# A change to a kernel

A Trainium2 kernel in raw Bass. Each change is traced through the code before it is run; then its result is given, and at the end why.

## The inputs

From the reference program:

~~~python
D_MODEL = 1024
BATCH = 1
SEQ = 256
DEPTH = 2
M_HEADS = 4
M_HEAD_DIM = 128
M_WIDTH = M_HEADS * M_HEAD_DIM
M_CONV = 4
M_CHUNK = 128
M_INIT = -1e30
ROPE_DIM = 64
ROPE_THETA = 10000.0
S_HEADS = 8
S_HEAD_DIM = ROPE_DIM
S_WIDTH = S_HEADS * S_HEAD_DIM
S_KV_RANK = 256
IDX_HEADS = 4
IDX_DIM = ROPE_DIM
IDX_TOPK_MAX = 256
S_QBLOCK = 64
DA_HEADS = 4
DA_HEAD_DIM = ROPE_DIM
DA_V_DIM = 2 * DA_HEAD_DIM
DA_WIDTH = DA_HEADS * DA_V_DIM
DA_QBLOCK = 128
N_BRANCH = 3
BRANCH_WIDTH = 512
FF_DIM = ((8 * D_MODEL + 3 * 256 - 1) // (3 * 256)) * 256
EPS = 1e-6
_SEG_SIZES = (
    2 * M_WIDTH,
    M_WIDTH,
    M_WIDTH,
    2 * M_HEADS,
    S_WIDTH,
    S_KV_RANK,
    IDX_HEADS * IDX_DIM,
    IDX_DIM,
    IDX_HEADS,
    2 * DA_HEADS * DA_HEAD_DIM,
    2 * DA_HEADS * DA_HEAD_DIM,
    DA_WIDTH,
    N_BRANCH * D_MODEL,
)
IN_COLS = sum(_SEG_SIZES)
RET_HEADS = 4
RET_QK_DIM = D_MODEL // RET_HEADS
RET_V_DIM = 2 * RET_QK_DIM
RET_V_TOTAL = RET_HEADS * RET_V_DIM
def setup_inputs(seed=0):
    out = dict(first_inputs(seed))
    for name, value in second_inputs(seed + 1).items():
        if name != "x":
            out[name + "_2"] = value
    return out
def setup_inputs(seed=0):
    import zlib
    import numpy as np
    out = dict(_drawn_inputs(seed))
    spreads = {}
    factors = {'b_gate': 2.691,
     'dsa_kv_norm_g': 3.349,
     'dsa_q_norm_g': 3.19,
     'dsa_k_norm_g': 8.0,
     'norm_ffn0_2': 3.4,
     'norm_final_2': 22.844,
     'norm_mix0_2': 4.488,
     'norm_mix1_2': 8.0,
     'norm_ffn1_2': 64.0}
    for name, (base, spread) in spreads.items():
        noise = np.random.default_rng([zlib.crc32(name.encode()), seed]).standard_normal(out[name].shape)
        drawn = base * np.exp(spread * noise) if base else spread * noise
        out[name] = __import__('jax').numpy.asarray(drawn.astype(out[name].dtype))
    for name, factor in factors.items():
        out[name] = (out[name] * factor).astype(out[name].dtype)
    return out
~~~

## The kernel

This version passes the check below. Parts that the changes do not touch are left out, as marked.

~~~python
import math
from contextlib import ExitStack
import numpy as np
import concourse.bass as bass
from concourse import mybir
F32 = mybir.dt.float32
F32R = mybir.dt.float32r
I32 = mybir.dt.int32
ALU = mybir.AluOpType
ACT = mybir.ActivationFunctionType
AX = mybir.AxisListType
P = 128
D = 1024
KT = D // P
SEQ = 256
TT = SEQ // P
DEPTH = 2
HALF = 512
EPS = 1e-6
NEG = -1e30
TAKEN = -3e38
M_HEADS, M_DH = 4, 128
S_HEADS, HD = 8, 64
KV_RANK = 256
IDX_HEADS = 4
TOPK = 64
DA_HEADS = 4
C_QK, C_V, C_O, C_IF = 0, 1024, 1536, 2048
C_SQ, C_CKV, C_IQ, C_IK, C_IW, C_DQ, C_DK, C_DV, C_G = 2056, 2568, 2824, 3080, 3144, 3148, 3660, 4172, 4684
IN_COLS = 7756
FF1 = 2816
RH = 4
D_FF = 3584
NE = 8
UNIT = 2048
RING = 6
SPLITS = 4
# ... lines 38 to 44 stand in the diff
PARAMS = 6
TABLE_LOADS = 2
GROUPS = D_FF // HALF
EXPERT_SPLIT = NE * 6 * GROUPS
ZW = IN_COLS - C_O + 4
ZF = TT * ZW
K_C2, K_S2, K_ID = 0, 128, 256
K_DIAG = K_ID + P
K_CMT = K_DIAG + P
K_UT = K_CMT + 384
K_ONE = K_UT + P
K_IOTA = K_ONE + P
K_TRI = K_IOTA + 256
K_COLS = K_TRI + NE * NE
K_COSR, K_SINR, K_DECAY = 0, 256, 512
K2_COLS = K_DECAY + RH * 384
G_MIX, G_FFN, G_CB, G_CW, G_MN, G_KV, G_DO = 0, 16, 32, 48, 112, 120, 124
G_MIX0, G_FFN0, G_MIX1, G_FFN1, G_CW2 = 126, 134, 142, 150, 158
G_ROWS = 182
class Signal:
    def __init__(self, name, sem):
        self.name, self.sem = name, sem
        self.marked, self.seen = 0, {}
    def tick(self, n=1):
        self.marked += n
        return n
class Engine:
    def __init__(self, eng, name, points):
        self.eng, self.name = eng, name
        self.points, self.at_point = points, {}
    def next(self, sig, n=1):
# ... lines 76 to 82 left out
def build(nc, a, out, token_rows, expert_rows):
    ctx = ExitStack()
    with ctx:
# ... lines 86 to 96 left out
        x = sb("x_resid", [P, TT, D])
# ... lines 98 to 110 left out
        fin_g = ybuf[:, K2_COLS:K2_COLS + D]
# ... lines 112 to 139 left out
        xs = sb("xs", [P, TT, D])
        xnT = sb("xnT", [P, KT, SEQ])
        kv = xs
        xn = ybuf[:, 0:TT * D].rearrange("p (t d) -> p t d", t=TT)
# ... lines 144 to 176 left out
        ffn_row = overlay("expert_norm_row", 20 * K, [P, D])
# ... lines 178 to 193 left out
        high_places = {
            "A1": both_tiles(C_G), "A2": both_tiles(C_G + D), "E": both_tiles(C_IF), "D": both_tiles(C_DQ),
            "B": overlay("probs_high", at_pbuf + 4 * 3 * HALF, [P, UNIT], F32R),
            "Y": ybuf_tmp_high[:, 0:UNIT],
            "H": overlay("heads_high0", at_heads, [P, UNIT], F32R),
            "G": overlay("heads_high1", at_heads + 4 * UNIT, [P, UNIT], F32R),
        }
        xs_high = both_tiles(C_G + 2 * D).rearrange("p t (k s) -> p t k s", s=SEQ)
        kv_parts = overlay("kv_parts", at_pbuf, [P, 2, 2, SEQ], F32R)
        y_parts[2][1] = overlay("branch_low", at_tile + at_gates + 4 * 2 * D, [P, 4, SEQ], F32R)
        rope_cos = tmp[:, 2, :].rearrange("p (a t d) -> p a t d", a=4, t=TT)
        rope_sin = tmp[:, 3, :].rearrange("p (a t d) -> p a t d", a=4, t=TT)
        bank = [ctx.enter_context(nc.psum_tensor(f"bank{i}", [P, HALF], F32)) for i in range(8)]
# ... lines 207 to 218 left out
        zeros = table2[:, 0:D]
        def gathered(c, tt):
            return table2[:, tt * D:(tt + 1) * D] if c else xs[:, tt, :]
# ... lines 222 to 322 left out
        def column_place(unit, k=1, width=UNIT):
            chunk, i = unit
            p = high_places[COLUMNS[chunk].split()[i]]
# ... lines 326 to 328 left out
        def gate_column(br):
            return C_G + br // 2 * D
# ... lines 331 to 351 left out
        def _(eng):
# ... lines 353 to 362 left out
            open_banks = set()
# ... lines 364 to 392 left out
            def take_column(shape, chunk):
                n = issued[0]
                issued[0] += 1
                i = column_unit[chunk] = column_unit.get(chunk, -1) + 1
                name = COLUMNS[chunk].split()[i]
                column_free.append(place_read.get(name, []) + place_free.pop(name, []))
                k, width = shape
                unit_of_column.append((n, shape, (chunk, i)))
# ... lines 401 to 403 left out
                return [v.rearrange("p t (k c) -> p t k c", c=width) for v in (column_place((chunk, i), k, width), low)]
# ... lines 405 to 413 left out
            def fill(pool):
                i = turn.get(pool, 0)
                while pool[i % len(pool)] in open_banks:
# ... lines 417 to 421 left out
            def hand(ins, b, who):
                sig, banks = (for_act, act_banks) if who == "act" else (for_dve, dve_banks)
                ins.then_inc(sig.sem, sig.tick())
                banks.append(b)
                last[b] = [(act_freed if who == "act" else dve_freed, sig.marked)]
# ... lines 427 to 517 left out
            def feature_split_first(who):
                b = [fill(ALL) for _ in range(2)]
                open_banks.update(b)
# ... lines 521 to 534 left out
                open_banks.difference_update(b)
            def chunk_split(who, after_first=None):
                b = [fill(ALL) for _ in range(TT)]
                open_banks.update(b)
# ... lines 539 to 552 left out
                open_banks.difference_update(b)
# ... lines 554 to 578 left out
                            if k == ntile - 1:
                                hand(ins, bs[2 * h + tt], "dve")
                                point("x")
                        if (h, k) == (1, ntile - 2):
                            half_done(ins)
                    half_added[h] = for_dve.marked
                half_done(sig=for_dve)
                point(name)
                for start in LOW:
                    if bs[2] not in (LOW * 2)[start:start + 2] and bs[3] not in (LOW * 2)[start:start + 2]:
                        turn[LOW] = start
            def xnT_wait():
                eng.wait_ge(act_freed.sem, pe.point("xnT", act_freed))
                eng.wait_ge(dve_freed.sem, pe.point("xnT", dve_freed))
            def xn_tile(k, tt):
                return xnT[:, k, tt * P:(tt + 1) * P]
            def chunk_tiles(n, bias=None):
                views = [take((4, n)), take((4, n))]
                for tt in range(TT):
                    b = fill(ALL)
                    if bias is not None:
                        mm(bank[b][:, 0:n], bias_row[:, bias:bias + 1].broadcast_to([P, P]), bias_parts[:, 0:n], True, False)
                    for k in range(KT):
                        ins = mm(bank[b][:, 0:n], xn_tile(k, tt), views[k // 4][:, k % 4, :],
                                 k == 0 and bias is None, k == KT - 1)
                    hand(ins, b, "act")
                    if tt == TT - 1:
                        read_by(for_act, 2)
                    yield
            def chunk(n):
                for _ in chunk_tiles(n):
# ... lines 610 to 616 stand in the diff
                    if bias is not None and u == 0:
                        for tt in range(TT):
                            mm(bank[b[tt]][:, 0:n], bias_row[:, bias:bias + 1].broadcast_to([P, P]), bias_parts[:, 0:n],
                               True, False)
                    w = take_column((4, n), chunk)
                    ins = []
                    for tt in range(TT):
                        c = slice(tt * P, (tt + 1) * P)
# ... lines 625 to 631 stand in the diff
                        columns_done(used, 1)
                    else:
                        hand(ins[3], b[0], "act")
                        hand(ins[7], b[1], "act")
                        open_banks.difference_update(b)
                        columns_done(for_act, 1)
                    yield
            def split_feature_major(who):
                w = [take_column((4, 512), "qk") for _ in range(2)]
                for fp in range(2):
                    b = fill(ALL)
                    for f in range(2):
                        for k in range(KT):
                            c = (2 * fp + f) * P
                            ins = mm3(bank[b][:, f * SEQ:(f + 1) * SEQ], lambda i: row(w[k // 4][i], k % 4)[:, c:c + P],
                                      lambda i: mix_part(i, k), k == 0, k == KT - 1)
                    hand(ins, b, who)
                    point("qk")
                columns_done(for_act, 2)
            def feature_major(who, first):
                views = []
                b = [fill(LOW) for _ in range(2)]
                open_banks.update(b)
                for tt in (1, 0):
                    for fp in range(2):
                        if tt == 1:
                            views.append(take((KT, 256)))
                        for f in range(2):
                            c = f * P
                            o = bank[b[fp]][:, f * SEQ + tt * P:f * SEQ + (tt + 1) * P]
                            for k in range(KT):
                                if (fp, f) == (0, 0) and k % 4 == 0:
                                    eng.wait_ge(dve_freed.sem, pe.point("xnT half", dve_freed))
                                ins = mm(o, views[fp][:, k, c:c + P], xn_tile(k, tt), k == 0, k == KT - 1)
                            if first and (tt, fp, f) == (1, 0, 1):
                                turn_loaded(0)
                            if (tt, fp, f) == (1, 1, 0):
# ... lines 669 to 672 left out
                open_banks.difference_update(b)
                read_by(for_act if who == "act" else for_dve, 2)
            def tiles(body, big):
# ... lines 676 to 681 left out
            def gate_or_up(n, who, big=None, between=None, after_unit=None):
                b = [fill(LOW), fill(LOW)]
                shape = (4, 512) if n == 512 else (8, 256)
                for first in range(0, KT, shape[0]):
# ... lines 686 to 698 left out
                    if between is not None and first == 0:
                        body(1)
                        between()
                        ins = body(0)
                    else:
                        ins = tiles(body, big)
# ... lines 705 to 713 left out
            def turn_hidden(n, big=None, pool=LOW):
# ... lines 715 to 719 left out
                ins = tiles(body, big)
# ... lines 721 to 729 left out
            def down_split(n, first, ends, big=None, units=(0, 1)):
                eng.wait_ge(hidden_low.sem, hidden_at[0])
                for u in units[:n // 256]:
# ... lines 733 to 739 left out
                    ins = tiles(body, big)
# ... lines 741 to 750 left out
            def down_halves(big):
                eng.wait_ge(hidden_low.sem, hidden_at[0])
                w = []
                for h in range(2):
                    for u in range(2):
# ... lines 756 to 762 left out
                        ins = tiles(body, big)
# ... lines 764 to 817 left out
            def ffn(groups, by_half):
                for i, (_, n) in enumerate(groups):
                    if i > 1:
                        turn_hidden(groups[i - 1][1])
                        hidden_at[0] = hidden_low.marked
                    gate_or_up(n, "act", between=None if i else lambda: turn_residual(1),
                               after_unit=(lambda: turn_first(groups[0][1])) if i == 1 else None)
                    gate_or_up(n, "dve")
                    if i == 1:
                        for b in HIGH:
                            free_bank(b)
                    if 0 < i < len(groups) - 1:
                        down_split(groups[i - 1][1], i == 1, False)
                n, n_last = groups[-2][1], groups[-1][1]
                down_split(n, False, False, units=(0,))
                turn_hidden(n_last)
                if n_last == 256:
                    (down_by_half if by_half else down_by_tile)([(n, 1, False), (n_last, 0, True)])
                else:
                    down_split(n, False, False, units=(1,))
                    down_by_half([(n_last, 0, True), (n_last, 1, True)])
            eng.wait_ge(ident_loaded.sem, pe.next(ident_loaded, 16))
            def layer(li):
                if li == 0:
                    turn_loaded(1)
                    tile_row(1)
                place_read.clear()
                column_unit.clear()
                low_in[0] = xs_low.rearrange("p (t k) s -> p t k s", t=TT)
                feature_major("act", li == 0)
                split_feature_major("act")
                def columns(z_chunk, name):
                    if name in COLUMNS:
                        for _ in split_chunk(z_chunk[1], name):
                            pass
# ... lines 853 to 861 stand in the diff
                eng.wait_ge(kvn_dve.sem, pe.next(kvn_dve))
                transposes(lambda i: yb[:, i % 2, (i // 2) * P:(i // 2 + 1) * P], 4, "act")
                point("ckvT")
                give_low(last_bank[0])
                kv_ready = x_low.marked
                columns(z_if_sq, "sq")
                eng.wait_ge(rope_dve.sem, pe.next(rope_dve))
                transposes(lambda i: zc(i % 2, C_IQ + (i // 2) * P, P), 4, "act")
                transposes(lambda i: work[:, i * P:(i + 1) * P], 2, "act")
                point("index heads")
                eng.wait_ge(act_freed.sem, pe.point("sq", act_freed))
                b = fill(ALL)
                for g in range(2):
                    for tt in range(TT):
                        c = g * SEQ + tt * P
                        ins = mm(bank[b][0:4, c:c + P], zc(tt, C_IF + 4 * g, 4), ident, True, True)
                hand(ins, b, "dve")
                columns(z_v, "v")
                eng.wait_ge(act_freed.sem, pe.point("index heads", act_freed))
                for tt in range(TT):
                    for odd in range(2):
                        b = fill(ALL)
                        q = slice(64 * odd, 64 * odd + 64)
                        n = (tt + 1) * P
                        for i in range(2):
                            ins = mm(bank[b][:, i * n:(i + 1) * n], iqT[q, i, tt * P:(tt + 1) * P], ikT[q, 0:n],
                                     True, True)
                        hand(ins, b, "dve")
                def turn_heads(q_of, k_of):
                    eng.wait_ge(rope_dve.sem, pe.next(rope_dve, 2))
                    for of in (q_of, k_of):
# ... lines 893 to 905 left out
                def turn_branch(parts=False):
                    for half in range(2):
                        transposes(lambda i: yb[:, i % 2, (2 * half + i // 2) * P:(2 * half + i // 2 + 1) * P], 4,
                                   "act")
                        if parts:
                            point("branch part")
                            give_low(last_bank[0])
                    point("branch")
# ... lines 914 to 916 left out
                def split_branch(br, ahead_of_last=None):
                    eng.wait_ge(act_freed.sem, pe.point("branch", act_freed))
# ... lines 919 to 927 left out
                                          lambda i: row(w[k // 2][i], k % 2)[:, h * HALF:(h + 1) * HALF], k == 0, k == 3)
                            hand(ins, b, "dve")
                    columns_done(for_dve, 2)
                    point(f"branch {br}")
                columns(z_o, "o")
                eng.wait_ge(x_low.sem, kv_ready)
                w = take_column((2, 1024), "kv")
                for tt in range(TT):
                    for h in range(2):
                        b = fill(ALL)
                        for k in range(2):
                            ins = mm3(bank[b][:, :], lambda i: kv_parts[:, i, k, tt * P:(tt + 1) * P],
                                      lambda i: row(w[i], k)[:, h * HALF:(h + 1) * HALF], k == 0, k == 1)
                        hand(ins, b, "act")
                columns_done(for_act, 1)
                point("kv")
                columns(z_dq, "dq")
                tiles_dk = chunk_tiles(z_dk[1])
                next(tiles_dk)
                turn_heads(lambda tt, c: zc(tt, C_SQ + c, P), lambda tt, c: kv[:, tt, c:c + P])
                place_free["E"] = [(for_act, for_act.marked)]
                next(tiles_dk)
                next(tiles_dk, None)
                point("dk")
                head_scores(0)
                place_free["H"] = [(for_dve, for_dve.marked)]
                eng.wait_ge(gate_in_low.sem, pe.next(gate_in_low))
                low_in[0] = xnT_low
                columns(z_dv, "dv")
                def turn_probs(j):
                    eng.wait_ge(prob_act.sem, 12 * li + j + 1)
# ... lines 959 to 972 stand in the diff
                    eng.wait_ge(act_freed.sem, pe.point("pT", act_freed))
                    for i, h in enumerate(hs):
                        for s in range(tt + 1):
                            c = (i * (tt + 1) + s) * P
                            ins = mm(bank[bo][:, h * HD:(h + 1) * HD], pT[:, j % 2, c:c + P],
                                     kv[:, s, HALF + h * HD:HALF + (h + 1) * HD], s == 0, s == tt)
                    if j in (1, 5):
# ... lines 980 to 986 stand in the diff
                turn_heads(lambda tt, c: zc(tt, C_DQ + c, P), lambda tt, c: zc(tt, C_DK + c, P))
                place_free["D"] = [(for_act, for_act.marked)]
                mlstm_values()
                split_branch(1)
                for _ in first_gates:
                    pass
                eng.wait_ge(yb_dve.sem, pe.next(yb_dve))
                turn_branch(True)
                head_scores(2)
                place_free["G"] = [(for_dve, for_dve.marked)]
                between = gate_tiles(2)
                for _ in range(3):
                    next(between)
                steps = [(0, 0), (1, 0), (1, 1)]
                def turn_diff(tt, jj):
                    eng.wait_ge(diff_dve.sem, pe.next(diff_dve))
                    transposes(lambda i: pbuf[:, 2 * (tt + jj), i * P:(i + 1) * P], 4, "act")
                    point("pT")
                turn_diff(*steps[0])
                next(between)
                next(between, None)
                half_free.append((for_act, for_act.marked))
                eng.wait_ge(act_freed.sem, pe.point("dv", act_freed))
                for n, (tt, jj) in enumerate(steps):
                    if n < 2:
                        turn_diff(*steps[n + 1])
                    if jj == 0:
                        bo = fill(ALL)
                    eng.wait_ge(act_freed.sem, pe.point("pT", act_freed))
                    for i in range(4):
                        h = i if tt == 0 else 2 * jj + i // 2
# ... lines 1018 to 1023 left out
                place_free["B"] = [(for_dve, for_dve.marked)]
# ... lines 1025 to 1040 left out
            def mlstm_weights(between):
# ... lines 1042 to 1056 left out
                for h in range(4):
# ... lines 1058 to 1065 left out
                    if h % 2 == 0:
                        next(between)
# ... lines 1068 to 1131 left out
            for part, who in (("C", "act"), ("h", "dve"), ("B", "dve")):
# ... lines 1133 to 1173 left out
            def gather(big):
                eng.wait_ge(pick_dve.sem, pe.next(pick_dve))
                for pair in ((0, 1), (2, 3)):
# ... lines 1177 to 1188 left out
                    for b, ins in zip(bs, tiles(half, big)):
# ... lines 1190 to 1192 left out
            def turn_tokens(e, big, pairs):
                eng.wait_ge(tokens_loaded.sem, 16 * e)
                for pair in pairs:
# ... lines 1196 to 1205 left out
                    for b, ins in zip(bs, tiles(half, big)):
# ... lines 1207 to 1266 left out
        def _(eng):
# ... lines 1268 to 1326 left out
            def column_highs(*units):
                for unit in units:
                    c = nth_column[0]
                    nth_column[0] += 1
                    n, (k, width), named = unit_of_column[c]
                    assert named == (unit[:-1], int(unit[-1])), (named, unit)
                    eng.wait_ge(loaded[n % RING].sem, 16 * (n // RING + 1))
                    for sig, value in column_free[c]:
                        eng.wait_ge(sig.sem, value)
                    A(column_place(named, k, width), ring[:, n % RING, 0:k * width].rearrange("p (t c) -> p t c", t=TT),
                      ACT.Copy).then_inc(column_high.sem, column_high.tick())
# ... lines 1338 to 1423 left out
            def layer(li):
# ... lines 1425 to 1435 left out
                column_highs("qk0", "qk1")
                mix_high(0)
                for c in range(4):
                    b = take()
                    A(cpad[:, 2 * c:2 * c + 2, 3:SEQ + 3], b[:, :].rearrange("p (f t) -> p f t", f=2), ACT.Copy)
                    for j in range(2):
                        f = 2 * c + j
                        last_tap, bias = (gcol[:, r + f:r + f + 1] for r in (G_CW + (4 * li + 3) * KT, G_CB + li * KT))
                        ins = A(mqkT[:, f, :], b[:, j * SEQ:(j + 1) * SEQ], ACT.Identity, scale=last_tap, bias=bias)
                    ins.then_inc(act_freed.sem, act_freed.tick())
                    if c < 2:
                        column_highs(f"ckv{c}")
                column_highs("ix0", "ix1")
# ... lines 1449 to 1473 left out
                def gates(branch):
                    for i in range(2):
                        if i == 1:
                            column_highs("g20", "g21")
                        z_evac(gate_column(branch) + i * HALF, HALF, ACT.Sigmoid)
# ... lines 1479 to 1485 left out
                def exps(highs_at):
                    for j in range(6):
                        column_highs(*highs_at.get(j, ()))
                        tt, ns, hs = score_bank(j)
                        eng.wait_ge(score_dve.sem, act.next(score_dve))
                        for i, h in enumerate(hs):
                            h += 8 * tt
                            s = pbuf[:, j, i * ns:(i + 1) * ns]
                            ins = A(s, s, ACT.Exp, scale=-1.0, bias=nmax[:, h:h + 1], accum_out=psum_row[:, 0, h:h + 1])
# ... lines 1495 to 1501 left out
                column_highs("sq0", "sq1")
# ... lines 1503 to 1508 left out
                column_highs("v0", "v1")
                column_highs("o0")
                z_evac(*z_if_sq)
                head_squares(z_head(C_SQ), 8, lambda tt: kA + 25 * tt, in_yb)
                head_roots(0, 8)
                copy(iqT[:, :, :].rearrange("p f t -> p (f t)"))
                copy(ikT[:, :], SEQ)
                column_highs("o1")
                for tt in range(TT):
                    copy(v_ext[:, tt, :, 0:M_DH], view=lambda b: b[:, :].rearrange("p (h d) -> p h d", h=4))
                column_highs("kv0")
                eng.wait_ge(absf_dve.sem, act.next(absf_dve))
                f = rowf[:, ROW_LOG, :]
                A(f, f, ACT.Exp, scale=-1.0).then_inc(act_step.sem, act_step.tick())
                eng.wait_ge(act_step.sem, act.latest(act_step))
                A(f, f, ACT.Ln, bias=1.0).then_inc(logf_act.sem, logf_act.tick())
                for f in range(KT):
                    eng.wait_ge(conv_dve.sem, act.next(conv_dve))
                    A(mqkT[:, f, :], mqkT[:, f, :], ACT.Silu).then_inc(silu_act.sem, silu_act.tick())
                z_evac(*z_o, ACT.Sigmoid)
                column_highs("dv0")
                for tt in range(TT):
                    for h in range(2):
                        copy(kv[:, tt, h * HALF:(h + 1) * HALF])
                head_squares(lambda tt, h: kv[:, tt, h * HD:(h + 1) * HD], 8, lambda tt: kB + 8 * tt, in_yb)
                roots(hsum[:, 2, kB:kY], hsum[:, 1, kB:kY])
                column_highs("dv1")
                z_evac(*z_dq)
                head_squares(z_head(C_DQ), 8, lambda tt: kA + 25 * tt + 8, in_yb)
                head_roots(8, 16)
                z_tile(0, *z_dk)
                turned_heads(0)
                z_tile(1, *z_dk)
                exps({2: ("g10",), 5: ("g11",)})
                head_squares(z_head(C_DK), 8, lambda tt: kA + 25 * tt + 16, in_yb)
                z_evac(*z_dv)
                column_highs("g12")
                def gate_tiles(i):
                    for tt in range(TT):
                        b = take()
                        A(zc(tt, gate_column(1) + i * HALF, HALF), b[:, :], ACT.Sigmoid).then_inc(act_freed.sem, act_freed.tick())
                for j in range(6):
                    copy(pT[:, j % 2, :])
                    if j == 0:
                        head_roots(16, 24)
                    if j == 1:
                        gate_tiles(0)
# ... lines 1556 to 1562 stand in the diff
                A(floor[:, 1, :], floor[:, 0, :], ACT.Exp).then_inc(floor_act.sem, floor_act.tick())
                for h in range(M_HEADS):
                    eng.wait_ge(dve_freed.sem, act.point("exponents", dve_freed))
# ... lines 1566 to 1575 stand in the diff
                gates(0)
                evac_features(G_MN + 4 * li, y_parts[0][0], (0, 1))
                exps({3: ("g22",)})
                column_highs("g23")
                def last_gates(tts, i):
                    for tt in tts:
                        b = take()
                        A(zc(tt, gate_column(2) + i * HALF, HALF), b[:, :],
                          ACT.Sigmoid).then_inc(act_freed.sem, act_freed.tick())
                last_gates((0, 1), 0)
                column_highs("b00")
                for j in range(3):
                    copy(pT[:, j % 2, :])
                    if j == 0:
                        column_highs("b01")
                        last_gates((0, 1), 1)
                column_highs("b20")
                ready_root()
                eng.wait_ge(dve_freed.sem, act.point("diff out", dve_freed))
                out_squares()
                column_highs("b21")
                for half in range(2):
                    b = take()
                    ins = A(y_parts[2][0][:, 2 * half:2 * half + 2, :].rearrange("p f t -> p (f t)"), b[:, :], ACT.Copy,
                            scale=dgain[:, li:li + 1])
                    ins.then_inc(act_freed.sem, act_freed.tick())
                half_highs(2)
                for h in range(2):
                    for kp in (2 * h, 2 * h + 1):
                        copy(merged_parts[0][:, 2 * kp:2 * kp + 2, :].rearrange("p f t -> p (f t)"))
                    half_highs(1)
# ... lines 1607 to 1678 left out
            for c in range(4):
                half_highs(2)
                eng.wait_ge(dve_freed.sem, act.point("conv2 B", dve_freed))
# ... lines 1682 to 1700 left out
        def _(eng):
# ... lines 1702 to 1721 left out
            def norm_inverse():
                eng.wait_ge(squares.sem, dve.next(squares))
                then(V.tensor_tensor(xsum[:, 0, :], xhalf[:, 0, :], xhalf[:, 1, :], ALU.add))
                mean_squares(xsum[:, 1, :], xsum[:, 0, :], D)
# ... lines 1726 to 1741 left out
            def tile_inverse(tt):
# ... lines 1743 to 1745 left out
                mean_squares(xsum[:, 1, one], xsum[:, 0, one], D)
                inverse_root(xsum, one).then_inc(tile_rstd.sem, tile_rstd.tick())
                eng.wait_ge(tile_rstd.sem, dve.latest(tile_rstd))
            def loaded_tile(gain, tt):
# ... lines 1750 to 1761 left out
                mean_squares(xsum[:, 1, one], xsum[:, 0, one], D)
# ... lines 1763 to 1919 left out
            def rope(src, nh, tt, inverse=None, gained=None, dst=None, done=None):
# ... lines 1921 to 1929 left out
                H = HD // 2
                V.tensor_tensor(t[:, :, 0:H], v[:, :, H:HD], s2[:, :, 0:H], ALU.mult)
                then(V.tensor_tensor(t[:, :, H:HD], v[:, :, 0:H], s2[:, :, H:HD], ALU.mult))
# ... lines 1933 to 1987 left out
            def column_lows(*units):
                for unit in units:
                    c = nth_column[0]
                    nth_column[0] += 1
                    n, (k, width), named = unit_of_column[c]
                    assert named == (unit[:-1], int(unit[-1])), (named, unit)
                    eng.wait_ge(column_high.sem, c + 1)
                    low, whole = (r[:, n % RING, 0:k * width].rearrange("p (t c) -> p t c", t=TT) for r in (ring_low, ring))
                    V.tensor_tensor(low, whole, column_place(named, k, width).bitcast(F32),
                                    ALU.subtract).then_inc(column_low.sem, column_low.tick())
# ... lines 1998 to 2002 left out
            def convolve(li):
                for f in range(KT):
                    if f in (2, 4):
                        column_lows(f"ckv{f // 2 - 1}")
# ... lines 2007 to 2009 left out
                    o = mqkT[:, f, :]
                    for j in range(3):
                        ins = V.scalar_tensor_tensor(o, cpad[:, f, j:j + SEQ], w[j], o, ALU.mult, ALU.add)
                        if j < 2:
                            then(ins)
                    ins.then_inc(conv_dve.sem, conv_dve.tick())
            def head_mean_squares(o, i, n):
                eng.wait_ge(head_sums.sem, dve.next(head_sums))
                mean_squares(o, i, n)
            def out_norm():
                head_mean_squares(hsum[:, 1, kY:kY + 8], hsum[:, 0, kY:kY + 8], P)
                then(inverse_root(hsum, slice(kY, kY + 8)))
                for tt in range(TT):
                    y = heads(yb[:, tt, :], 4)
                    ins = V.tensor_tensor(y, y, bc(hsum[:, 3, kY + 4 * tt:kY + 4 * tt + 4], P), ALU.mult)
                return ins
            def mlstm_weights():
                b = take()
                V.tensor_copy(floor[:, 0:5:4, :],
                              b[:, 0:16].rearrange("p (a c) -> p a c", a=2)).then_inc(dve_freed.sem, dve_freed.tick())
                def exponents(h):
                    b = take()
                    V.tensor_tensor(pbuf[:, h, 0:SEQ], b[:, 0:SEQ], const[:, K_CMT:K_CMT + SEQ], ALU.add)
                    ins = V.tensor_tensor(pbuf[:, h, SEQ:384], b[:, P:SEQ], const[:, K_CMT + SEQ:K_CMT + 384], ALU.add)
                    ins.then_inc(dve_freed.sem, dve_freed.tick())
                exponents(0)
                for h in range(M_HEADS):
                    if h < 3:
                        exponents(h + 1)
                    b = take()
                    eng.wait_ge(decay_act.sem, dve.next(decay_act))
# ... lines 2041 to 2046 stand in the diff
                d, r = (floor[:, i, :].rearrange("p (h t) -> p h t", h=M_HEADS) for i in (2, 3))
                for h in range(M_HEADS):
                    banks.append(take()[:, 0:258].rearrange("p (t c) -> p t c", t=TT))
                    ins = V.tensor_copy(d[:, h, :], banks[h][:, :, 128])
                then(ins)
                then(V.scalar_tensor_tensor(d, d, -1.0, d, ALU.mult, ALU.max))
                then(V.tensor_tensor(d, d, floor[:, 1, :].rearrange("p (t h) -> p h t", t=TT), ALU.max))
                then(V.reciprocal(r, d))
                for h in range(M_HEADS):
                    for tt in range(TT):
                        ins = V.tensor_scalar(yb[:, tt, h * P:(h + 1) * P], banks[h][:, tt, 0:128], r[:, h, tt:tt + 1], None,
                                              ALU.mult)
                    ins.then_inc(dve_freed.sem, dve_freed.tick())
            def mlstm_outputs():
                then(out_norm())
                eng.wait_ge(act_freed.sem, dve.point("o", act_freed))
                for tt in range(TT):
                    ins = V.tensor_tensor(yb[:, tt, :], yb[:, tt, :], zc(tt, C_O, HALF), ALU.mult)
                ins.then_inc(yb_dve.sem, yb_dve.tick())
            def top_keys():
                for tt in range(TT):
                    n, o = (P, 0) if tt == 0 else (SEQ, P)
                    acc = idx[:, o:o + n]
                    for n_th, h in enumerate((0, 2, 1, 3)):
                        if h < 2:
                            b = take()
                        ps = b[:, h // 2 * n:(h // 2 + 1) * n]
                        w = iw[:, tt, h:h + 1]
                        t = acc if h == 0 else tmp[:, n_th % 2, 0:n]
                        ins = V.tensor_scalar(t, ps, 0.0, w, ALU.max, ALU.mult)
# ... lines 2077 to 2104 left out
            def layer(li):
# ... lines 2106 to 2115 left out
                column_lows("qk0")
                mix_low(0)
                column_lows("qk1")
# ... lines 2119 to 2121 left out
                column_lows("ix0", "ix1")
# ... lines 2123 to 2127 left out
                def rope_from_z(col, i, between=()):
                    for tt in range(TT):
                        if tt:
                            column_lows(*between)
# ... lines 2132 to 2145 left out
                column_lows("sq0", "sq1")
# ... lines 2147 to 2159 left out
                column_lows("v0", "v1")
                head_mean_squares(z_heads(1, 0, 8), z_heads(0, 0, 8), HD)
                column_lows("o0")
# ... lines 2163 to 2166 left out
                column_lows("o1", "kv0")
# ... lines 2168 to 2174 left out
                column_lows("dv0", "dv1")
# ... lines 2176 to 2180 left out
                column_lows("g10", "g11")
# ... lines 2182 to 2185 left out
                column_lows("g12")
# ... lines 2187 to 2190 left out
                for tt in range(TT):
                    if tt == 1:
                        column_lows("g00")
# ... lines 2194 to 2201 left out
                            if br == 2 and (h, tt) == (1, 1):
                                turned_low(0)
                                turned_low(1)
                                half_lows(1)
                            b = take()
                            g = zc(tt, gate_column(br) + h * HALF, HALF)
                            m = xs[:, tt, h * HALF:(h + 1) * HALF]
                            if first:
                                emptied(V.tensor_tensor(m, b[:, :], g, ALU.mult))
                            else:
                                t = tmp[:, 2 * (tt % 2) + h, :]
                                emptied(V.tensor_tensor(t, b[:, :], g, ALU.mult))
                                ins = V.tensor_tensor(m, m, t, ALU.add)
                                if br == 0:
                                    then(ins)
                                elif tt == TT - 1:
                                    ins.then_inc(mrg_dve.sem, mrg_dve.tick())
                def branch_lows(br, gain=None):
                    for half in range(2):
                        eng.wait_ge(act_freed.sem, dve.point("branch part", act_freed))
                        b = bank[low_banks[nth_low[0]]]
                        nth_low[0] += 1
                        high, low = y_parts[br]
                        if gain is None:
                            high, low = (y[:, 2 * half:2 * half + 2, :].rearrange("p f t -> p (f t)") for y in (high, low))
                            ins = V.tensor_tensor(low, b[:, :], high.bitcast(F32), ALU.subtract)
                        else:
                            for j in range(2):
                                f = 2 * half + j
                                ins = V.scalar_tensor_tensor(low[:, f, :], b[:, j * SEQ:(j + 1) * SEQ], gain(f),
                                                             high[:, f, :].bitcast(F32), ALU.mult, ALU.subtract)
# ... lines 2233 to 2239 stand in the diff
                column_lows("g02", "g03")
                mlstm_outputs()
                column_lows("g20", "g21")
                branch_lows(0, lambda f: gcol[:, G_MN + 4 * li + f:G_MN + 4 * li + f + 1])
                scores(lambda tt: cz[:, P:SEQ] if tt == 0 else causal2)
                column_lows("g22")
                eng.wait_ge(prob_act.sem, 12 * li + 12)
                then(V.reciprocal(psum_row[:, 1, :], psum_row[:, 0, :]))
                then(V.tensor_scalar(psum_row[:, 2, :], psum_row[:, 1, :], lam[:, 3, li:li + 1], None, ALU.mult))
                for n in range(8):
                    tt, h = n // 4, n % 4
                    ns = SEQ if tt else P
                    j = 2 * (1 + h // 2) if tt else 0
                    cols = slice((h % 2) * ns, (h % 2 + 1) * ns) if tt else slice(h * ns, (h + 1) * ns)
                    c = 8 * tt + 2 * h
                    t = tmp[:, n % 2, 0:ns]
                    then(V.tensor_scalar(t, pbuf[:, j + 1, cols], psum_row[:, 2, c + 1:c + 2], None, ALU.mult))
                    p = pbuf[:, j, cols]
                    ins = V.scalar_tensor_tensor(p, p, psum_row[:, 1, c:c + 1], t, ALU.mult, ALU.add)
                    if n in (3, 5, 7):
                        ins.then_inc(diff_dve.sem, diff_dve.tick())
                    if n == 3:
                        column_lows("g23")
                column_lows("b00", "b01")
                for tt in range(TT):
                    b = take()
                    V.tensor_copy(yb[:, tt, :], b[:, :]).then_inc(dve_freed.sem, dve_freed.tick())
                eng.wait_ge(dve_freed.sem, dve.latest(dve_freed))
                column_lows("b20")
                out_norm().then_inc(yb_dve.sem, yb_dve.tick())
                column_lows("b21")
# ... lines 2271 to 2462 left out
            for tt in range(TT):
                tile_inverse(tt)
                for h in range(TT if tt else 1):
                    c = slice(h * HALF, (h + 1) * HALF) if tt else slice(0, D)
# ... lines 2467 to 2469 left out
        def _(eng):
# ... lines 2471 to 2475 left out
            H = HD // 2
            eng.wait_ge(tables_loaded.sem, 16 * TABLE_LOADS)
            eng.wait_ge(params.sem, 16 * PARAMS)
            for li in range(DEPTH):
                eng.wait_ge(xs_dve.sem, pool.next(xs_dve, TT))
                gain = qk_gain[:, :, li, :].unsqueeze(2).broadcast_to([P, 4, TT, HD])
                nc.gpsimd.tensor_tensor(rope_sin[:, :, :, 0:H], sin[:, :, :, 0:H], gain[:, :, :, H:HD], ALU.mult)
                nc.gpsimd.tensor_tensor(rope_sin[:, :, :, H:HD], sin[:, :, :, H:HD], gain[:, :, :, 0:H], ALU.mult)
# ... lines 2484 to 2507 left out
        def _(eng):
# ... lines 2509 to 2557 left out
            for li in range(DEPTH):
                w_in = a["w_in"][li]
                def gates(branch):
                    for i in range(2):
                        columns(w_in, C_G + (2 * branch + i) * HALF)
                def branch(br):
# ... lines 2564 to 2579 left out
                branch(1)
# ... lines 2581 to 2583 left out
                branch(0)
                branch(2)
# ... lines 2586 to 2598 left out
            for col in (D, 2 * D, 0):
# ... lines 2600 to 2623 left out
            for tt, c in ((0, slice(0, D)), (1, slice(0, HALF)), (1, slice(HALF, D))):
# ... lines 2625 to 2635 left out
    for tt in range(TT):
# ... lines 2637 to 2665 left out
def kernel(**inputs):
    import concourse.bacc as bacc
    from concourse.bass_utils import run_bass_kernel_spmd
# ... lines 2669 to 2679 left out
    w = arrays["moe_w_down_2"].reshape(NE, 2 * GROUPS, 2, P, D).transpose(0, 1, 3, 2, 4)
# ... lines 2681 to 2683 left out
    out = nc.dram_tensor("out", (1, SEQ, D), F32, kind="ExternalOutput").ap()
    token_rows = nc.dram_tensor("token_rows", (NE * SEQ, D), F32, kind="Internal").ap()
    expert_rows = nc.dram_tensor("expert_rows", ((NE - 1) * SEQ + 1, D), F32, kind="Internal").ap()
# ... lines 2687 to 2689 left out
~~~

## The check

Each version is built for the chip and then run in the instruction-level simulator with its race detector on. The run must end, and the outputs must be finite and agree with the reference within bounds. A version can fail by a data race, a semaphore race, a deadlock, NaN or inf, wrong values, a read of memory that it has not written, or a refusal by the build. The simulator fills memory that was never written with NaN and refuses most reads of bytes that still belong to an earlier tile.

## Change 1, to the kernel above

~~~diff
--- before.py
+++ after.py
@@ -38,7 +38,7 @@
 HALVES = 4
 LAYER_HALVES = DEPTH * KT
 COLUMNS = {"qk": "A1 A2", "ckv": "B Y", "ix": "A1 A2", "sq": "B Y", "v": "A1 A2", "o": "B A1", "kv": "A2", "dv": "A1 A2",
-           "g1": "E H A2 E", "b1": "A2 D", "g0": "H E A2 H", "g2": "A2 D E H", "b0": "G D", "b2": "H B"}
+           "g1": "E H A2 E", "b1": "A2 E", "g0": "H D A2 H", "g2": "A2 D E H", "b0": "G D", "b2": "H B"}
 RET_HALVES = 8 * 2 + 8 * 4 + 2 * KT
 OUT_HALVES = LAYER_HALVES + RET_HALVES + 12 * 2
 EARLY = 4
@@ -610,7 +610,7 @@
                     pass
             def mix_part(i, k):
                 return low_in[0][:, k // 4, k % 4, :] if i else xs_high[:, k // 4, k % 4, :]
-            def split_chunk(n, chunk, bias=None, by_tile=False):
+            def split_chunk(n, chunk, bias=None, by_tile=()):
                 b = [fill(ALL) for _ in range(TT)]
                 open_banks.update(b)
                 for u in range(2):
@@ -625,7 +625,7 @@
                         for k in range(4 * u, 4 * u + 4):
                             ins.append(mm3(bank[b[tt]][:, 0:n], lambda i: mix_part(i, k)[:, c], lambda i: row(w[i], k % 4),
                                            k == 0 and bias is None, k == KT - 1))
-                        if by_tile and tt == 0:
+                        if u in by_tile and tt == 0:
                             yield
                     if u == 0:
                         ins[-1].then_inc(used.sem, used.tick())
@@ -853,9 +853,9 @@
                     else:
                         chunk(z_chunk[1])
                     point(name)
-                def gate_tiles(branch, by_tile=False):
+                def gate_tiles(branch, by_tile=((), ())):
                     for i in range(2):
-                        yield from split_chunk(512, f"g{branch}", 6 * li + 2 * branch + i, by_tile)
+                        yield from split_chunk(512, f"g{branch}", 6 * li + 2 * branch + i, by_tile[i])
                     point("gates")
                 columns(z_ckv, "ckv")
                 columns(z_index, "ix")
@@ -959,14 +959,14 @@
                     transposes(lambda i: pbuf[:, j, i * P:(i + 1) * P], 4, "act")
                     point("pT")
                 eng.wait_ge(bias_made.sem, 1)
-                between = gate_tiles(1)
+                between = gate_tiles(1, ((), (1,)))
                 next(between)
                 turn_probs(0)
                 for j in range(6):
                     tt, _, hs = score_bank(j)
                     if j < 5:
                         turn_probs(j + 1)
-                    if j != 1 and j < 4:
+                    if j != 1 and j < 5:
                         next(between)
                     if j in (0, 2):
                         bo = fill(ALL)
@@ -980,7 +980,7 @@
                         hand(ins, bo, "dve")
                 next(between, None)
                 point("dsa")
-                first_gates = gate_tiles(0, True)
+                first_gates = gate_tiles(0, ((0,), ()))
                 mlstm_weights(first_gates)
                 eng.wait_ge(dve_freed.sem, pe.point("dsa", dve_freed))
                 turn_branch(True)
@@ -1556,7 +1556,7 @@
                         column_highs("g13")
                     if j == 3:
                         column_highs("g00")
-                    if j == 4:
+                    if j == 5:
                         gate_tiles(1)
                 column_highs("b10")
                 eng.wait_ge(dve_freed.sem, act.point("floor", dve_freed))
@@ -1566,10 +1566,12 @@
                     for s, c in enumerate((slice(0, SEQ), slice(SEQ, 384))):
                         ins = A(pbuf[:, h, c], pbuf[:, h, c], ACT.Exp, bias=floor[:, 4, 4 * s + h:4 * s + h + 1])
                     ins.then_inc(decay_act.sem, decay_act.tick())
+                    if h == 1:
+                        column_highs("b11")
                 for half in range(2):
                     copy(y_parts[1][0][:, 2 * half:2 * half + 2, :].rearrange("p f t -> p (f t)"))
                 turned_heads(2)
-                column_highs("b11", "g01", "g02", "g03")
+                column_highs("g01", "g02", "g03")
                 eng.wait_ge(dve_freed.sem, act.point("mlstm values", dve_freed))
                 out_squares()
                 eng.wait_ge(dve_freed.sem, act.point("branch 1", dve_freed))
@@ -2041,6 +2043,8 @@
                     ins = V.scalar_tensor_tensor(pbuf[:, h, 0:384], b[:, 0:384], M_DH ** -0.5, pbuf[:, h, 0:384],
                                                  ALU.mult, ALU.mult)
                     ins.then_inc(dve_freed.sem, dve_freed.tick())
+                    if h in (0, 2):
+                        column_lows(f"b1{h // 2}")
             def mlstm_values():
                 eng.wait_ge(floor_act.sem, dve.next(floor_act))
                 banks = []
@@ -2233,7 +2237,6 @@
                         ins.then_inc(x_low.sem, 1)
                 mlstm_weights()
                 branch_lows(1)
-                column_lows("b10", "b11")
                 mlstm_values()
                 column_lows("g01")
                 merge(1, True)
~~~

### Trace

1. The hunks in diff order.
 - COLUMNS: second unit of `b1` moves from place D to E, second unit of `g0` from E to D. Both are column ranges of z.
 - `split_chunk`: `by_tile` becomes a tuple of unit numbers.
 - The test becomes `u in by_tile and tt == 0`, so it decides after which unit's tile 0 the generator yields.
 - `gate_tiles` on PE: one tuple for each half `i`.
 - PE DSA loop: `gate_tiles(1, ((), (1,)))`, and `next(between)` also at j == 4.
 - `first_gates`: `((0,), ())`.
 - ACT: `gate_tiles(1)` moves from j == 4 to j == 5 of the pT copies.
 - ACT: `column_highs("b11")` moves into the decay loop after h == 1.
 - DVE: `column_lows` of b10 and b11 move into `mlstm_weights` after h == 0 and h == 2, and the old call after `branch_lows(1)` goes.

2. Place swap: can b11's high half overwrite live bytes in E? E is `both_tiles(C_IF)`, columns 2048 to 3071. `g1` is "E H A2 E", so g10 and g13 were there before. `take_column` appends `place_read.get(name, []) + place_free.pop(name, [])`, and `column_highs` waits on every pair of it before writing. g13 is unit u == 1 of half 1 and ends in `columns_done(for_act, 1)`. The body that fills `place_read` is left out, but the call names the signal. PE reads g13 only after its low part exists, so DVE's read of the high part is older too. The value waited on is a `for_act` count, which step 6 returns to.

3. g01 in D: D is `both_tiles(C_DQ)`, columns 3148 to 4171, exactly dq and dk. PE sets `place_free["D"] = [(for_act, for_act.marked)]` after `turn_heads` of dq and dk. When is g01 taken? `mlstm_weights(first_gates)` shows `next(between)` at h = 0 and h = 2. With `(0,)` for half 0 the yields are g00 tile 0, g00 end, g01 end, then g02, g03. Two steps cover g00 only. g01 is taken in `for _ in first_gates`, after `split_branch(1)`, so it pops the D entry. Later g21 (D) and g22 (E) inherit the `place_read` of g01 and b11. The swap holds as far as the lines show.

4. Column order. PE takes g10, g11, g12, g13, g00, b10, b11, g01, g02, g03. ACT issues g13, g00, b10, then b11 in the loop, then `column_highs("g01", "g02", "g03")`: the same order, so the `named` assertion holds. DVE issues g00, then b10 at h = 0, b11 at h = 2, then g01: the same order. The slot of b11 is the one of unit n - 6, g10, long consumed. Can the moved DVE waits lock? At h = 2 DVE waits for b11's `column_high`, which ACT issues after its h == 1 decay. That decay needs the exponents that DVE gave before its own h = 1. ACT's b11 waits only for g13 to be read, which PE does before `mlstm_weights`. No cycle appears.

5. The number of steps of `between` in the DSA loop. `((), (1,))` yields after g10, g11, g12, after g13 tile 0, and after g13's end: five. Steps: one before the loop, then j = 0, 2, 3, 4. That is five, and `next(between, None)` after the loop runs `point("gates")` and stops. The count agrees. At j = 3 g13 tile 0 is issued, at j = 4 tile 1.

6. Where is the bank of tile 0 handed over? In the else branch, after both tiles:
 `hand(ins[3], b[0], "act")`, `hand(ins[7], b[1], "act")`.
 `hand` does `ins.then_inc(sig.sem, sig.tick())` and `banks.append(b)`. So the increment is hung on ins[3], an instruction issued at j = 3, while the list entry and count come at j = 4. Is there another act hand between the two? At j = 4 `if j < 5: turn_probs(j + 1)` runs before `next(between)`. Its `transposes(lambda i: pbuf[:, j, ...], 4, "act")` hands a bank to ACT.

7. Real numbers. Let `for_act.marked` be m after `turn_probs(4)`, which is called at j = 3.
 Build order then: g13 tile 0 (no hand), PV of j = 3 (hand to dve only at j 1 and 5), `turn_probs(5)` gets m+1 and its bank enters `act_banks`, g13 tile 1, ins[3] gets m+2, ins[7] gets m+3.
 Queue order on PE: the transposes of probs 4 (count m), ins[3] of g13 (count m+1), the matmuls of j = 3, the transposes of probs 5 (m+2), ins[7] (m+3).
 The Trainium skill states, on its TensorE page, that matmuls start and complete in program order, so the (m+1)-th increment is always the one of ins[3].

8. What does ACT do with m+1? Its order is copy pT 0 to 5, then `gate_tiles(1)` at j == 5, which matches the build order of `act_banks`: probs 5, gate tile 0, gate tile 1. The body of `take` on ACT is left out. The list and the tick per hand give the bank of probs 5 for the entry with count m+1. That wait is met when ins[3] finishes, before PE has issued the transposes of probs 5. So `copy(pT[:, 5 % 2, :])` reads a PSUM bank that PE is still to write, with nothing ordering the two.

9. Does some other wait close it? ACT's j = 5 copy follows its j = 4 copy and `column_highs("g00")` of j = 3; neither depends on PE past ins[3]. `turn_probs(5)` waits on `prob_act`, which holds PE back, not ACT. A second conflict follows: pT slot 1 holds probs 3, read by the matmuls of j = 3, which PE issues after ins[3]. The copy of j = 5 writes slot 1 and was ordered behind those reads only by the transposes of probs 5. That is an SBUF write against PE reads, also unordered.

10. Did the earlier code hang the increment out of order? In the old `gate_tiles(1)` both tiles of g13 lay in one step, with no act hand between them. In the old `first_gates` the split unit reached by the printed steps is g00, which is u == 0 and hands nothing. The new yield inside u == 1 is what puts a hand between. For g13 itself the last count, m+3, is on ins[7] and stays right, so step 2 stands.

11. Is it a semaphore race instead? All increments of `for_act` come from PE in order, so which increment meets each wait is fixed. The fault is that the wait names the wrong instruction. That makes it an unordered access, PSUM first, rather than an ambiguous count. Wrong values could follow, but a race detector meets the access first.

12. Weighing. The place swap, column order, ring and new DVE and ACT positions close on the printed lines. The tile-wise yield in g13 shifts the `for_act` counts by one around `turn_probs(5)`. ACT is released to copy that bank, and to overwrite pT slot 1, too early on every schedule. The forecast is a data race between PE's transposes of probs 5 (or its reads of pT) and ACT's copy.

Verdict before the run: it fails with a data race (chance of passing: 5 in 100).

### Result

The version failed with a data race.

~~~text
PsumBankConflict: PSUM bank conflict (core 0): Activation READ(bank3) and the earlier PE WRITE(bank3) both use PSUM bank 3, partitions 0-31, and nothing orders them: the earlier instruction is PE instruction #706 and engine Activation is only synchronized with PE instructions through #698.
Prior Instruction I-865 :  PE Matmult out=[dt.float32@bank3_set+384:[[512, 128], [1, 128]]] in=[dt.float32@const_set+256:[[1472, 128], [1, 128]], dt.float32@pbuf_set+2944:[[3072, 128], [1, 128]]] start_tensor_calc=True stop_tensor_calc=True is_transpose=True tile_size=(128, 128) tile_position=(0, 0)  update:S[bank_for_act]++1
Current Instruction I-20114 : ACT Activation wait:S[bank_for_act]>=39 out=[dt.float32@pT_set+512:[[1024, 128], [1, 512]]] in=[dt.float32@bank3_set:[[512, 128], [1, 512]], 0, 1, 0] func=ActivationFunctionType.Copy  update:S[act_emptied]++1
~~~

## Trying a fix

Steps 6 to 8 found it: `I-20114` waits for `bank_for_act` 39, step 7's m+1, which the late `hand(ins[3], b[0], "act")` left on g13's tile 0. PE #698 is therefore likely ins[3], while transpose #706 still writes bank 3. The hand must precede the yield, and ACT must take tile 0 before probs 5.

~~~diff
--- before.py
+++ after.py
@@ -626,4 +626,6 @@
                             ins.append(mm3(bank[b[tt]][:, 0:n], lambda i: mix_part(i, k)[:, c], lambda i: row(w[i], k % 4),
                                            k == 0 and bias is None, k == KT - 1))
+                        if u == 1:
+                            hand(ins[-1], b[tt], "act")
                         if u in by_tile and tt == 0:
                             yield
@@ -632,6 +634,4 @@
                         columns_done(used, 1)
                     else:
-                        hand(ins[3], b[0], "act")
-                        hand(ins[7], b[1], "act")
                         open_banks.difference_update(b)
                         columns_done(for_act, 1)
@@ -1544,6 +1544,6 @@
                 z_evac(*z_dv)
                 column_highs("g12")
-                def gate_tiles(i):
-                    for tt in range(TT):
+                def gate_tiles(i, tts=range(TT)):
+                    for tt in tts:
                         b = take()
                         A(zc(tt, gate_column(1) + i * HALF, HALF), b[:, :], ACT.Sigmoid).then_inc(act_freed.sem, act_freed.tick())
@@ -1557,6 +1557,6 @@
                     if j == 3:
                         column_highs("g00")
-                    if j == 5:
-                        gate_tiles(1)
+                    if j >= 4:
+                        gate_tiles(1, (j - 4,))
                 column_highs("b10")
                 eng.wait_ge(dve_freed.sem, act.point("floor", dve_freed))
~~~

Tile 0 now gets m+1, probs 5 m+2 and tile 1 m+3, in PE's issue order. ACT takes probs 4, tile 0, probs 5, tile 1, the same order, and the copy into pT slot 1 again follows the reads of j = 3. Both banks stay open until tile 1 ends. Unsplit chunks keep their counts. The risk is in left-out code around the moved b10 and b11 lows and the swapped places, which the first fault may have hidden. Chance of passing: 87 in 100.

The patched version passed the check.

The pass confirms that hands in queue order, with ACT's takes in the same order, remove the conflict in the simulator; the patched version was not run on a chip. It cures the fault. PE still issues g13 tile by tile, but ACT's evacuation of tile 0 returns from j == 5 to j == 4. The run tested all hunks together, the moved columns and swapped places included. No other printed place shows the slip.

## Why change 1 failed

The deciding rule is in the code: `hand` ticks and appends when it is called, but the increment fires where `ins` stands in the PE queue, so the hands on one semaphore must be made in queue order. Before the change, both hands of g13 fell in one step, with no act hand between.

A chip is exposed too: the Trainium skill's PSUM page says that a TensorE write and a ScalarE read overlapping in one bank and quadrant raise `PSUM_COLLISION` and return wrong data.

The trace in hindsight. The forecast was right; steps 6 to 8 decided it.

Step 4, "ACT's b11 waits only for g13 to be read", is false: `column_highs` also waits on `loaded[n % RING].sem`.

Step 8, "before PE has issued the transposes of probs 5", is not established: PE's queue is 64 deep, so they may be queued. What is certain is that nothing makes ACT wait for their completion.

Step 10, "the split unit reached by the printed steps is g00", is false: the printed `for _ in first_gates` loop also ran through the old tile splits of g01 and g03, which are u == 1. Its body is `pass`, so no act hand fell between, and the step's conclusion stands.

Steps 2, 3 and 8 rested partly on left-out bodies (`columns_done`, `mlstm_weights`, ACT's `take`). The patched version keeps the place swap and the moved columns, and its pass settles those doubts for the simulator. Step 9's second conflict, on pT slot 1, is absent there, since the copy again waits for the transposes of probs 5.

To carry over. When a change adds a yield between issuing an instruction and attaching its counted semaphore increment, list the increments on that semaphore in queue order and in bookkeeping order. Any other hand on that semaphore falling in between shifts which instruction each wait stands for.
